# A change to a kernel

A Trainium2 kernel in Tile. Each change is traced through the code before it is run; then its result is given, and at the end why.

## The inputs

From the reference program:

~~~python
D_MODEL = 1024
BATCH = 1
SEQ = 512
DEPTH = 2
GRID_W = 64
CTX_LEN = 256
N_EVEN = (DEPTH + 1) // 2
N_ODD = DEPTH // 2
HEAD_DIM_A = 64
E_A = D_MODEL
HEADS_A = E_A // HEAD_DIM_A
E_B = D_MODEL
LORA_W = 64
LORA_A = 64
SHORT_CONV = 3
E_C = 2 * D_MODEL
CONF_CONV = 31
PROJ_EVEN = 4 * E_A + 4 * E_B
EVEN_SPLITS = [E_A, 2 * E_A, 3 * E_A, 4 * E_A, 4 * E_A + E_B, 4 * E_A + 2 * E_B, 4 * E_A + 3 * E_B]
RMS_EPS = 1e-6
LN_EPS = 1e-5
GN_EPS = 64e-5
kernel_name = "hybrid_rwkv7_shortconv_conformer_dit"
_drawn_inputs = setup_inputs
def setup_inputs(seed: int = 0) -> dict:
    key = jax.random.key(seed)
    ks = iter(jax.random.split(key, 40))
    nrm = lambda shape, s: jax.random.normal(next(ks), shape, jnp.float32) * s
    uni = lambda shape, lo, hi: jax.random.uniform(next(ks), shape, jnp.float32, lo, hi)
    D = D_MODEL
    return {
        "x": nrm((BATCH, SEQ, D), 1.0),
        "c": nrm((BATCH, D), 1.0),
        "ctx": nrm((BATCH, CTX_LEN, D), 1.0),
        "c_ctx": nrm((D,), 1.0),
        "mod_w": nrm((DEPTH, D, 3 * D), 0.5 * D ** -0.5),
        "mod_b": nrm((DEPTH, 3 * D), 0.01),
        "g_pre": 1.0 + nrm((DEPTH, D), 0.02),
        "g_post": 1.0 + nrm((DEPTH, D), 0.02),
        "ev_w_in": nrm((N_EVEN, D, PROJ_EVEN), D ** -0.5),
        "ev_w_out": nrm((N_EVEN, E_A + E_B, D), (E_A + E_B) ** -0.5),
        "ev_mu_rkv": uni((N_EVEN, 3, E_A), 0.0, 1.0),
        "ev_mu_wa": uni((N_EVEN, 2, D), 0.0, 1.0),
        "ev_w0": uni((N_EVEN, 2, E_A), -6.0, -0.5),
        "ev_w1": nrm((N_EVEN, 2, D, LORA_W), D ** -0.5),
        "ev_w2": nrm((N_EVEN, 2, LORA_W, E_A), 0.5 * LORA_W ** -0.5),
        "ev_a0": nrm((N_EVEN, 2, E_A), 0.1),
        "ev_a1": nrm((N_EVEN, 2, D, LORA_A), D ** -0.5),
        "ev_a2": nrm((N_EVEN, 2, LORA_A, E_A), 0.5 * LORA_A ** -0.5),
        "ev_k_k": 0.85 + nrm((N_EVEN, E_A), 0.05),
        "ev_k_a": 1.0 + nrm((N_EVEN, E_A), 0.05),
        "ev_r_k": nrm((N_EVEN, 2, HEADS_A, HEAD_DIM_A), 0.1),
        "ev_lnx_w": 1.0 + nrm((N_EVEN, E_A), 0.02),
        "ev_lnx_b": nrm((N_EVEN, E_A), 0.01),
        "ev_sc_w": nrm((N_EVEN, SHORT_CONV, E_B), SHORT_CONV ** -0.5),
        "od_w_in": nrm((N_ODD, D, 3 * E_C), D ** -0.5),
        "od_dw_w": nrm((N_ODD, CONF_CONV, E_C), CONF_CONV ** -0.5),
        "od_dw_b": nrm((N_ODD, E_C), 0.01),
        "od_ln_w": 1.0 + nrm((N_ODD, E_C), 0.02),
        "od_ln_b": nrm((N_ODD, E_C), 0.01),
        "od_w_out": nrm((N_ODD, E_C, D), E_C ** -0.5),
    }
def setup_inputs(seed=0):
    import zlib
    import numpy as np
    out = dict(_drawn_inputs(seed))
    spreads = {}
    factors = {'mod_b': 3.266,
     'g_pre': 3.867,
     'g_post': 6.965,
     'ev_mu_wa': 3.896,
     'ev_w1': 6.425,
     'ev_w2': 6.448,
     'ev_a0': 7.632,
     'ev_k_k': 22.088,
     'ev_k_a': 2.817,
     'ev_lnx_w': 200.0,
     'ev_lnx_b': 200.0,
     'od_dw_b': 8.0,
     'od_ln_w': 133.541,
     'od_ln_b': 200.0,
     'ctx': 3.237,
     'c_ctx': 7.036}
    for name, (base, spread) in spreads.items():
        noise = np.random.default_rng([zlib.crc32(name.encode()), seed]).standard_normal(out[name].shape)
        drawn = base * np.exp(spread * noise) if base else spread * noise
        out[name] = __import__('jax').numpy.asarray(drawn.astype(out[name].dtype))
    for name, factor in factors.items():
        out[name] = (out[name] * factor).astype(out[name].dtype)
    return out
~~~

## The kernel

This version passes the check below. Parts that the changes do not touch are left out, as marked.

~~~python
import math
from contextlib import ExitStack, nullcontext
import concourse.bass as bass
import concourse.tile as tile
from concourse import mybir
from concourse._compat import with_exitstack
F32 = mybir.dt.float32
F32R = mybir.dt.float32r
AF = mybir.ActivationFunctionType
ALU = mybir.AluOpType
PSUM = bass.MemoryType.PSUM
DRAM = bass.MemoryType.DRAM
P = 128
D = 1024
KT = 8
SEQ = 512
# ... lines 17 to 19 left out
CH = 64
NCTX = CTX // CH
NLAT = SEQ // CH
NCH = NCTX + NLAT
# ... lines 24 to 28 left out
HEAVY_AFTER = ((3, None, 3, 2), (5, None, None, None))
CONV_AFTER = (0, 2, 7, 6)
PA_ORDER = (((0, 0), (1, 1), (0, 1), (1, 0)),
            ((0, 1), (1, 0), (1, 1), (0, 0)))
HEAVY = ("VBOAN", "ANBV")
STAGE = ("OFPLSH", "OSPLHFC")
# ... lines 35 to 40 stand in the diff
GN_EPS = 64e-5
COLS = ([("c", 8), ("c_ctx", 8)],
        [("g_pre0", 8), ("mod_b0", 24), ("mu_wa", 16), ("mu_rkv", 24), ("w0", 16), ("a0", 16), ("k_k", 8)],
        [("k_a", 8), ("r_k", 16), ("lnx_w", 8), ("lnx_b", 8), ("sc_w", 24), ("mod_b1", 24), ("g_pre1", 8),
         ("g_post", 16)],
        [("ln_w", 16), ("ln_b", 16)])
@with_exitstack
def kernel_body(ctx: ExitStack, tc: tile.TileContext, I: dict, out: bass.AP):
    nc = tc.nc
    V, S, G, T = nc.vector, nc.scalar, nc.gpsimd, nc.tensor
    def mm(o, lhsT, rhs, start, stop):
        return T.matmul(o, lhsT, rhs, start=start, stop=stop)
    def mm3(o, ah, al, bh, bl, start, stop):
        T.matmul(o, ah, bh, start=start, stop=False)
        T.matmul(o, ah, bl, start=False, stop=False)
        T.matmul(o, al, bh, start=False, stop=stop)
# ... lines 57 to 60 left out
    ident = const("ident", [P, P])
# ... lines 62 to 65 left out
    nc.sync.dma_start(ident, I["ident"])
    colsrc = {
# ... lines 68 to 70 left out
        "lnx_w": I["ev_lnx_w"][0], "lnx_b": I["ev_lnx_b"][0], "sc_w": I["ev_sc_w"][0],
# ... lines 72 to 76 left out
    for gi, grp in enumerate(COLS):
        colt.append(const(f"cols{gi}", [P, sum(n for _, n in grp)]))
# ... lines 79 to 101 left out
    env = {"lo": V}
    def bank(name, tag):
        return ps.tile([P, 512], F32, tag=tag, name=name, bufs=2 if tag in ("at", "zo") else 1)
    def hilo(src, raw, hi, lo, eng=nc.sync):
        if eng:
            eng.dma_start(raw if len(src.shape) == 2 else raw.rearrange("p (k c) -> p k c", c=src.shape[2]), src)
        else:
            raw = src
        S.copy(hi, raw)
        env["lo"].tensor_tensor(out=lo, in0=raw, in1=hi, op=ALU.subtract)
        return hi, lo
    def outproj(m0, tags, ks, held, early=lambda k: (None, None, None)):
        acc = [[bank(f"o{m0 + m}{n}", tags[2 * m + n]) for n in range(2)] for m in range(2)]
        for k in ks:
# ... lines 116 to 131 left out
            for m in range(2):
                ms = slice(m * P, (m + 1) * P)
                for n in range(2):
                    ns = slice(n * 512, n * 512 + 512)
                    mm3(acc[m][n], yh[:, ms], yl[:, ms], wh[:, ns], wl[:, ns], k == ks[0], k == ks[-1])
        return acc
    l0, rs = ExitStack(), ExitStack()
    flip = {"mm": 0, "at": 0}
    I32 = mybir.dt.int32
    RMAGIC = float(0x5F3759DF - (1 << 22) - (1 << 31))
    def ps_mm(name):
        flip["mm"] ^= 1
        return ps.tile([P, 512], F32, tag=f"mm{flip['mm']}", name=name)
    def ps_at(name):
        return ps.tile([P, 512], F32, tag="at", name=name, bufs=2)
    cvp = l0.enter_context(tc.tile_pool(name="cvp", bufs=1, reuse_waits="tile"))
# ... lines 148 to 154 stand in the diff
    def w(tag, name, dt=F32):
        return wk.tile([P, SIZE.get(tag, 512)], dt, tag=tag, name=name, bufs=NBUF.get(tag, 1))
    def ch3(t, x=CH):
        return t.rearrange("p (c x) -> p c x", x=x)
    def small(name, shape):
# ... lines 160 to 164 left out
    ctr = small("ctr", [P, P])
    maskE = small("maskE", [P, 2, P])
    scm = small("scm", [P, NLAT * 66])
    sg = small("sg", [P, NLAT, 66])
    cx = small("cx", [P, NLAT, 66])
    Nt = small("Nt", [P, 16, 32])
    ss6 = small("ss6", [P, 16])
    lorl = [[cvp.tile([P, SEQ], F32R, tag=f"{t}{z}", name=f"{t}{z}") for z in range(2)] for t in ("tanhl", "xal")]
    hlat = tuple(hlp.tile([P, KT, SEQ], F32R, tag=t, name=t) for t in ("hlh", "hll"))
    E0 = w("E", "hctx", F32R).rearrange("p (a k c) -> p a k c", a=2, k=KT)
    hch, hcl = E0[:, 0], E0[:, 1]
# ... lines 176 to 183 stand in the diff
    def start():
        for gi, (grp, tag) in enumerate(zip(COLS, ("P", "kk", "kd", "a"))):
            rw = w(tag, f"rows{gi}")
            n_all = 0
            for nm, n in grp:
                src = colsrc[nm]
                while len(src.shape) > 1:
                    src = src.rearrange("a b -> (a b)" if len(src.shape) == 2 else "a b c -> (a b c)")
                nc.scalar.dma_start(rw[n_all : n_all + n, 0:P], src.rearrange("(a b) -> a b", b=P))
                n_all += n
            pt = ps_at(f"rowsT{gi}")
            T.transpose(pt[:, :n_all], rw[:n_all, 0:P], ident[:n_all, :n_all])
# ... lines 196 to 199 left out
        tokt = [w("AR", f"tok{j}") for j in range(6)]
# ... lines 201 to 204 left out
        mws = [E1[:, D * q : D * q + D] for q in range(4)] + [w("X", "mw4"), w("O", "mw5")]
        mp = ps.tile([P, 512], F32, tag="zo", name="mp", bufs=2)
        V.memset(mp, 0.0)
        for kt in range(KT):
            for b in range(2):
                mw = mws[(2 * kt + b) % 6]
                nc.sync.dma_start(mw, I["mod_w"][0, kt * P : (kt + 1) * P, b * D : b * D + D])
                for q in (2 * b, 2 * b + 1):
                    mm(mp[32 * q : 32 * q + 2, :], s2[:, kt, :], mw[:, q % 2 * 512 : q % 2 * 512 + 512],
                       kt == 0, kt == KT - 1)
        hp = [w(t, f"hp{k}") for k, t in enumerate(("UV", "UV", "BKt", "BKt", "BKt", "BKt", "BK", "BK"))]
        for j in range(6):
            rs = ss6[:, 8 + j : 9 + j]
            S.activation(hp[7], tokt[j], AF.Square, accum_out=ss6[:, j : j + 1])
            S.activation(rs, ss6[:, j : j + 1], AF.Sqrt, bias=epsr[:, 0:1], scale=1.0 / D)
            V.reciprocal(rs, rs)
            V.tensor_scalar(out=tokt[j], in0=tokt[j], scalar1=rs, scalar2=None, op0=ALU.mult)
# ... lines 222 to 224 left out
        for kt in range(KT):
            for (j0, nj, o0) in ((0, 2, 1), (2, 4, 259)):
                pt = ps_mm(f"xt{kt}_{j0}")
                for j in range(nj):
                    T.transpose(pt[:, j * P : (j + 1) * P], tokt[j0 + j][:, kt * P : (kt + 1) * P], ident)
                S.copy(hp[kt][:, o0 : o0 + nj * P], pt[:, : nj * P])
        mrow = E1[:, 0:512]
        V.tensor_copy(mrow[:, 0:256], mp[:, 0:256])
        S.copy(mrow[:, 256:512], mp[:, 256:512])
        mt = ps_at("mt")
        for j in range(4):
            T.transpose(mt[:, j * P : (j + 1) * P], mrow[:, j * P : (j + 1) * P], ident)
        V.tensor_tensor(out=modc0.rearrange("p (q j) b -> p q j b", q=4),
                        in0=mt.rearrange("p (j q x) -> p q j x", j=4, q=4)[:, :, :, 0:2],
                        in1=col("mod_b0", 0, 16).rearrange("p (q j) -> p q j", q=4).unsqueeze(3).to_broadcast([P, 4, 4, 2]),
                        op=ALU.add)
        V.scalar_tensor_tensor(out=gsc0, in0=modc0[:, 8:16, :], scalar=1.0,
                               in1=col("g_pre0", 0, 8).unsqueeze(2).to_broadcast([P, 8, 2]),
                               op0=ALU.add, op1=ALU.mult)
        for (z, n, d0) in ((1, CTX, 1), (0, SEQ, 259)):
            for kt in range(KT):
# ... lines 246 to 248 left out
                else:
                    V.tensor_scalar(out=hv, in0=hv, scalar1=gsc0[:, kt, z : z + 1],
                                    scalar2=modc0[:, kt, z : z + 1], op0=ALU.mult, op1=ALU.add)
                dh_, dl_ = (hch, hcl) if z else hlat
                S.copy(dh_[:, kt, :], hv)
                V.tensor_tensor(out=dl_[:, kt, :], in0=hv, in1=dh_[:, kt, :], op=ALU.subtract)
        V.tensor_scalar(out=omu, in0=col("mu_rkv", 0, 24), scalar1=-1.0, scalar2=1.0, op0=ALU.mult, op1=ALU.add)
        V.tensor_scalar(out=hmu, in0=col("mu_rkv", 0, 24), scalar1=0.5, scalar2=None, op0=ALU.mult)
        V.tensor_scalar(out=hka, in0=col("k_a", 0, 8), scalar1=0.5, scalar2=None, op0=ALU.mult)
        V.tensor_scalar(out=oka, in0=hka, scalar1=-1.0, scalar2=1.0, op0=ALU.mult, op1=ALU.add)
        ho = 0
        for nmh, nh in (("w0", 16), ("a0", 16), ("lnx_w", 8), ("lnx_b", 8), ("sc_w", 24)):
# ... lines 261 to 280 left out
    def lora(hp, w1):
        pwl, pal = (ps.tile([P, 512], F32, tag="zo", name=n, bufs=2) for n in ("pwl", "pal"))
# ... lines 283 to 297 left out
        for i, pl in enumerate((pwl, pal)):
# ... lines 299 to 301 left out
            for z in range(2):
                rows, hr, lr = (slice(64 * x, 64 * x + 64) for x in (z, i, 1 - i))
# ... lines 304 to 307 left out
    def w_half(src, name):
        raw = wp.tile([P, 512], F32, tag="wr", name="wr" + name, bufs=2)
        hi, lo = (wp.tile([P, 512], F32R, tag="w" + x, name=f"w{x}{name}", bufs=3) for x in "hl")
        return hilo(src, raw, hi, lo)
    def load_w(cb, name):
        lo_for(name)
        src = w_in[:, cb * P : (cb + 1) * P].rearrange("(k p) c -> p k c", p=P)
# ... lines 315 to 322 left out
        S.activation(res, pl, AF.Copy, scale=omu[:, j : j + 1])
        V.scalar_tensor_tensor(out=res[:, 1:n], in0=pl[:, 0 : n - 1], scalar=hmu[:, j : j + 1],
                               in1=res[:, 1:n], op0=ALU.mult, op1=ALU.add)
        V.scalar_tensor_tensor(out=res[:, 0 : n - 1], in0=pl[:, 1:n], scalar=hmu[:, j : j + 1],
                               in1=res[:, 0 : n - 1], op0=ALU.mult, op1=ALU.add)
# ... lines 328 to 347 left out
        st = state(False, b)
# ... lines 349 to 354 left out
        st = state(True, p)
# ... lines 356 to 369 left out
        V.tensor_scalar(out=y.bitcast(I32), in0=hx.bitcast(I32), scalar1=-0.5, scalar2=RMAGIC, op0=ALU.mult, op1=ALU.add)
# ... lines 371 to 374 left out
    def light(st, an=None):
# ... lines 376 to 381 left out
    def light0(st):
        lat, nm, parts = st["lat"], st["nm"], st["parts"]
        k_, r_ = st["k"], st.get("r")
        if lat:
# ... lines 386 to 393 left out
            for i in range(2):
                rows = slice(64 * i, 64 * i + 64)
# ... lines 396 to 403 left out
        def low_(i, z, name):
            pl = ps_at(name)
            if lat:
                rows = slice(64 * i, 64 * i + 64)
                mm(pl, lwh[:, i, z, :], lorl[i][z], True, False)
                mm(pl, lwl[rows, z, :], lorl[i][z][rows], False, True)
            else:
                rows = slice(64 * z, 64 * z + 64)
# ... lines 412 to 414 left out
        sq = w("tmp", "sq" + nm)
        for p, cs in parts:
            S.activation(sq[:, cs], k_[:, cs], AF.Square, scale=col("k_k", p))
        pl = ps_at("ss" + nm)
        mm(pl, blk, sq, True, True)
        ct = w("tmp", "rnc" + nm)
        V.transpose(ct, pl)
        rw = w("rnq", "rnq" + nm)
        rq, hx, ru = (rw[:, 16 * i : 16 * i + 16] for i in range(3))
        V.tensor_scalar(out=hx, in0=ct.rearrange("p (a b) -> p a b", b=32)[:, :, 0], scalar1=1e-24, scalar2=0.5,
                        op0=ALU.max, op1=ALU.mult)
        rsqrt(rq, hx, ru)
        rk = w("tmp", "rr" + nm)
        V.transpose(rk.rearrange("p (a b) -> p a b", b=32), rq.unsqueeze(2).to_broadcast([P, 16, 32]))
        kk = w("kk", "kk" + nm)
        for p, cs in parts:
            V.scalar_tensor_tensor(out=kk[:, cs], in0=k_[:, cs], scalar=col("k_k", p), in1=rk[:, cs],
                                   op0=ALU.mult, op1=ALU.mult)
        st["PC"], st["AR"], st["BK"] = [], [], []
        if lat:
            st["bon"] = bon = w("bon", "bon" + nm)
        st["kk"] = kk
    bufs = {}
    def buf(tag, st, z=0):
        key = (tag, st["lat"], st["p"] % 2, z)
        if key not in bufs:
            if tag == "E" and not st["lat"]:
                t = E1[:, st["p"] % 2 * 2 * D : st["p"] % 2 * 2 * D + 2 * D]
            else:
                t = w(tag, "%s%d%d%d" % key)
            bufs[key] = t.rearrange("p (h q x) -> p h q x", h=2, q=16) if tag == "E" else ch3(t, P)
        return bufs[key]
    def lightz(st, z):
        lat, nm, parts, low, kk = (st[x] for x in ("lat", "nm", "parts", "low", "kk"))
        k_, r_, bon = st["k"], st.get("r"), st.get("bon")
        pl = low(0, z, f"lw{nm}{z}")
        for p, cs in parts:
            S.activation(sg[:, cs.start // CH : cs.stop // CH, 1:65], ch3(pl[:, cs]), AF.Tanh,
                         bias=hc("w0", z * 8 + p), scale=0.5)
        S.activation(sg[:, :, 1:65], sg[:, :, 1:65], AF.Identity, bias=ones)
        pl = low(1, z, f"la{nm}{z}")
        a = w("a", f"a{nm}{z}")
        for p, cs in parts:
            S.activation(a[:, cs], pl[:, cs], AF.Tanh, bias=hc("a0", z * 8 + p), scale=0.5)
        cumf = w("P", f"P{nm}{z}")
        cum = ch3(cumf, 66)
        sgf = sg.rearrange("p c x -> p (c x)")
        V.tensor_tensor_scan(cumf, scm, sgf if z == 0 else sgf[:, ::-1], 0.0, ALU.mult, ALU.add)
        iP = ch3(w("tmp", f"iP{nm}{z}"))
        S.activation(iP, cum[:, :, 1:65], AF.Exp, scale=0.5 * KAPPA)
        S.activation(cumf, cumf, AF.Exp, scale=-0.5 * KAPPA)
        PC = w(f"PC{z}", f"PC{nm}{z}")
        S.copy(PC, cum[:, :, 64])
        st["PC"].append(PC)
        kd = w("kd", f"kd{nm}{z}")
        for p, cs in parts:
            V.tensor_scalar(out=kd[:, cs], in0=a[:, cs], scalar1=hka[:, p : p + 1], scalar2=oka[:, p : p + 1],
                            op0=ALU.mult, op1=ALU.add)
        V.tensor_tensor(out=kd, in0=kd, in1=k_, op=ALU.mult)
        if lat:
            p = st["p"]
            bt = w("tmp", "bt" + nm) if z else bon
            G.tensor_scalar(out=bt, in0=kd, scalar1=col("r_k", 8 * z + p), scalar2=None, op0=ALU.mult)
            if z:
                G.tensor_tensor(out=bon, in0=bon, in1=bt, op=ALU.add)
                G.tensor_tensor(out=bon, in0=bon, in1=r_, op=ALU.mult)
        V.scalar_tensor_tensor(out=a, in0=a, scalar=1.0, in1=kk, op0=ALU.add, op1=ALU.mult)
        AR = ch3(w("AR", f"AR{nm}{z}"), P)
        BK = ch3(w("BK", f"BK{nm}{z}"), P)
        kka, ba, kdc, Pr, iPr = ch3(kk), ch3(a), ch3(kd), cum, iP
        if z:
            Pr, iPr = Pr[:, ::-1, :], iP[:, ::-1, :]
            kka, ba = kka[:, :, ::-1], ba[:, :, ::-1]
        if not lat:
            for hs in (slice(0, 64), slice(64, 128)):
                V.memset(AR[hs, :, 64 - hs.start : 128 - hs.start], 0.0)
                V.scalar_tensor_tensor(out=AR[hs, :, hs], in0=kka[hs], scalar=-1.0, in1=Pr[hs, :, 0:CH],
                                       op0=ALU.mult, op1=ALU.mult)
        else:
            V.scalar_tensor_tensor(out=AR[:, :, 0:CH], in0=kka, scalar=-1.0, in1=Pr[:, :, 0:CH],
# ... lines 495 to 509 stand in the diff
            for gi, (z, g) in enumerate(PA_ORDER[lat]):
                with anchored(an, ha[gi]):
                    AR, BK = st["AR"][z], st["BK"][z]
                    u0 = z * NLAT + 4 * g
                    if not lat:
                        pa_ = ps_at(f"pa{nm}{z}{g}")
                        for c in range(4):
                            mm(pa_[:, c * P : c * P + P], BK[:, 4 * g + c, :], AR[:, 4 * g + c, :], True, True)
                        V.tensor_tensor(out=E[:, :, u0 : u0 + 4, :], in0=pa_.rearrange("p (c h x) -> p h c x", c=4, h=2),
                                        in1=maskE[:, z, 0:CH].unsqueeze(1).unsqueeze(1).to_broadcast([P, 2, 4, CH]),
                                        op=ALU.mult)
                        continue
                    pas = [ch3(ps_at(f"pa{nm}{z}{g}{h}"), P) for h in range(2)]
                    for c in range(4):
                        for h in range(2):
                            hs = slice(64 * h, 64 * h + 64)
                            mm(pas[h][:, c, :], BK[hs, 4 * g + c, :], AR[hs, 4 * g + c, :], True, True)
                    for h in range(2):
                        V.tensor_tensor(out=E[:, h, u0 : u0 + 4, :], in0=pas[h],
                                        in1=maskE[:, z : z + 1, :].to_broadcast([P, 4, P]), op=ALU.mult)
        def pb():
            for z, g in ((0, 0), (1, 1), (0, 1), (1, 0)):
                pb = ps_at(f"pb{nm}{z}{g}")
                for c in range(4):
# ... lines 534 to 549 stand in the diff
                pb = ps_at("pbon" + nm)
                mm(pb, blk, bon, True, True)
                V.scalar_tensor_tensor(out=bon, in0=pb, scalar=0.5, in1=v_, op0=ALU.mult, op1=ALU.mult)
        st["po"] = po
        for x in HEAVY[lat]:
            {"A": pa, "B": pb, "N": nt, "V": pv, "O": po}[x]()
    def solve(st):
        nm, E = st["nm"], st["E"]
        Xt = w("X", "X" + nm)
        X = Xt.rearrange("p (a b) -> p a b", b=32)
        Yt = w("Y", "Y" + nm)
        Y = Yt.rearrange("p (a b) -> p a b", b=16)
        tmp = w("xtmp", "xtmp" + nm)[:, 0:256]
        nc.sync.dma_start(Y, I["unit"])
        V.transpose(X.rearrange("p (r s) t -> p t r s", r=2),
                    Nt.rearrange("p q t -> p t q").unsqueeze(2).to_broadcast([P, 32, 2, 16]))
        for i in range(31, 0, -1):
            c0 = i // 2
            m = 16 - c0
            tv = tmp[:, : i * m].rearrange("p (a b) -> p a b", b=m)
            V.tensor_tensor(out=tv, in0=X[:, :i, i : i + 1].to_broadcast([P, i, m]),
                            in1=Y[:, i : i + 1, c0:].to_broadcast([P, i, m]), op=ALU.mult)
            V.tensor_tensor(out=Y[:, :i, c0:], in0=Y[:, :i, c0:], in1=tv, op=ALU.add)
        R1 = Nt
# ... lines 574 to 633 stand in the diff
        for j, z, c in jz:
            if i == 0:
                h_ = V.tensor_scalar(out=Hn[:, j, z, :], in0=u4[:, j, z, :], scalar1=pc(j, z, i), scalar2=None, op0=ALU.mult)
            else:
                h_ = V.scalar_tensor_tensor(out=Hn[:, j, z, :], in0=u4[:, j, z, :], scalar=pc(j, z, i),
# ... lines 639 to 645 stand in the diff
            st["HP"] = w("HP", f"HP{nm}_{i}").rearrange("p (j z x) -> p j z x", j=2, z=2)
            for j in range(2):
                for z in range(2):
                    S.activation(st["HP"][:, j, z, :], Hn[:, j, z, :], AF.Copy, scale=pc(j, z, i + 1))
    def scale_H(st, H, i):
        t = w("HP", f"HP{st['nm']}_{i}").rearrange("p (z x) -> p z x", z=2)
        for z in range(2):
            S.activation(t[:, z, :], H[:, z, :], AF.Copy, scale=st["PC"][z][:, i : i + 1])
        return t
    def chain_lat(st, i):
        nm, p = st["nm"], st["p"]
        UV, E, BKt, AR, PC = st["UV"], st["E"], st["BKt"], st["AR"], st["PC"]
        uh, nch = uhs[0], NLAT
        if i == 0:
            st["HP"] = scale_H(st, st["H"], 0)
# ... lines 661 to 715 stand in the diff
        proj(wt, pz, hlat)
        g = cvp.tile([P, SEQ], F32, tag="gz", name=f"g{nm}{p}")
        S.activation(g, pz, AF.Tanh, scale=0.5)
        V.scalar_tensor_tensor(out=g, in0=g, scalar=1.0, in1=pz, op0=ALU.add, op1=ALU.mult)
# ... lines 720 to 740 stand in the diff
        V.scalar_tensor_tensor(out=oT, in0=po, scalar=hc("lnx_w", p), in1=st["bon"], op0=ALU.mult, op1=ALU.add)
        V.scalar_tensor_tensor(out=oT, in0=oT, scalar=hc("lnx_b", p), in1=gz, op0=ALU.add, op1=ALU.mult)
        (nc.gpsimd if p == 7 else nc.sync).dma_start(ysp[p], oT)
    def fill(p):
        project(p, 0)
        gz = gate(p, 24, "za")
        nc.sync.dma_start(psp[p, 3], gz)
    def after(anchor):
        return tc.issue_after(anchor) if anchor is not None else nullcontext()
    def conv_branch(p, an=None):
# ... lines 751 to 756 left out
        S.copy(cg, pcg)
# ... lines 758 to 761 left out
        V.tensor_tensor(out=cx[:, :, 1:65], in0=ch3(pxb), in1=ch3(cg), op=ALU.mult)
        yb = cvp.tile([P, SEQ], F32, tag="yb", name=f"yb{p}")
        S.activation(ch3(yb), cx[:, :, 0:64], AF.Copy, scale=hc("sc_w", p))
        for j in (1, 2):
            V.scalar_tensor_tensor(out=ch3(yb), in0=cx[:, :, j : j + 64], scalar=hc("sc_w", 8 * j + p),
                                   in1=ch3(yb), op0=ALU.mult, op1=ALU.add)
# ... lines 768 to 771 left out
        V.tensor_tensor(out=yb, in0=pbg, in1=yb, op=ALU.mult)
# ... lines 773 to 778 left out
    first = hp, start_w1()
    lorc_ = w("bon", "lorc")
    lorc = [lorc_[:, 0:CTX], lorc_[:, CTX : 2 * CTX]]
    mac_ = w("O", "mac")
    mac = [mac_[:, 0:512], mac_[:, 512:1024]]
    mwr = [w("bon", f"mwr{i}") for i in range(2)]
    mu = {"n": 0}
    def modulate():
# ... lines 787 to 792 left out
        src = I["mod_w"][0, :, 2048 + c0 : 2560 + c0] if q == 0 else I["mod_w"][1, :, (q - 1) * D + c0 : (q - 1) * D + c0 + 512]
        for kt in range(KT):
            mw = mwr[kt % 2]
            nc.gpsimd.dma_start(mw, src[kt * P : (kt + 1) * P, :])
            G.tensor_scalar(out=mw if kt else acc, in0=mw, scalar1=s2[:, kt, 0:1], scalar2=None, op0=ALU.mult)
            if kt:
                G.tensor_tensor(out=acc, in0=acc, in1=mw, op=ALU.add)
    def modulated(u, anchor):
        if not 0 <= u < 8:
            return
        with after(anchor):
            mq = ps_at(f"mq{u}")
            for j in range(4):
                mm(mq[:, j : j + 1], mac[u % 2][:, j * P : (j + 1) * P], ones, True, True)
        q, j0 = u // 2, 4 * (u % 2)
        dst, bias = (gate0[:, j0 : j0 + 4], col("mod_b0", 16 + j0, 4)) if q == 0 else (
            modc1[:, 8 * q - 8 + j0 : 8 * q - 4 + j0], col("mod_b1", 8 * q - 8 + j0, 4))
        V.tensor_tensor(out=dst, in0=mq[:, 0:4], in1=bias, op=ALU.add)
        modulate()
    pt = {"n": 0}
    def point():
        for u, x in enumerate(MOD_POINT):
# ... lines 815 to 837 left out
    for s in range(12):
        st = sts[s]
# ... lines 840 to 849 left out
        for x in STAGE[s >= 4]:
# ... lines 851 to 865 left out
            elif x == "C":
                conv_branch(s - 3, st["anchor"])
                if s == 10:
                    rs.close()
                    op = rs.enter_context(tc.tile_pool(name="op", bufs=1, reuse_waits="tile", side="right"))
# ... lines 871 to 909 left out
    with ExitStack() as l1:
# ... lines 911 to 974 left out
        lq = rs.enter_context(tc.tile_pool(name="lq", bufs=1, reuse_waits="tile", side="right"))
# ... lines 976 to 985 left out
        V.tensor_tensor(out=dfl, in0=dfw, in1=dfh, op=ALU.subtract)
# ... lines 987 to 998 left out
        for n in range(4):
            ws = {}
            for part, tag in ((1, "wa"), (0, "wb")):
                for kt in range(0, KT, 2):
                    c0 = part * EC + n * 512
                    src = w1_in[kt * P : (kt + 2) * P, c0 : c0 + 512].rearrange("(a p) c -> p a c", p=P)
# ... lines 1005 to 1009 left out
            for m in range(4):
# ... lines 1011 to 1028 left out
                px = [bank(f"px{n}{m}{s}", "zo") for s in range(2)]
# ... lines 1030 to 1050 left out
        for j in range(16):
            pt = bank(f"at{j}", "at")
            for m in range(4):
                T.transpose(pt[:, m * P : (m + 1) * P], cres[m][j // 8][:, (j % 8) * P : (j % 8 + 1) * P], ident)
# ... lines 1055 to 1058 left out
            aT.append(t)
        ys = []
        for j in range(16):
            c0 = 2 * EC + j * P
            src = w1_in[:, c0 : c0 + P].rearrange("(k p) c -> p k c", p=P)
            pz = dense(f"pz{j}")
            wh, wl = split(src, f"wz{j}", "wz" if j else "wb")
            for kt in range(KT):
                ks = slice(kt * P, (kt + 1) * P)
# ... lines 1068 to 1073 left out
            S.copy(yh, zt)
            V.tensor_tensor(out=yl, in0=zt, in1=yh, op=ALU.subtract)
            ys.append((yh, yl))
# ... lines 1077 to 1084 left out
        for n in range(2):
            sl = slice(n * 512, n * 512 + 512)
            acc = [dense(f"f{n}{m}") if n == 0 else bank(f"f{n}{m}", ("at", "zo")[m // 2]) for m in range(4)]
            wf = {}
            def go(j, m):
                yh, yl = ys[j]
                ms = slice(m * P, (m + 1) * P)
                wh, wl = (t[:, (j % 2) * 512 : (j % 2) * 512 + 512] for t in wf[j // 2])
                mm3(acc[m], yh[:, ms], yl[:, ms], wh, wl, j == 0, j == 15)
            for j in range(16):
                if j % 2 == 0:
                    src = w2[j * P : (j + 2) * P, sl].rearrange("(a p) c -> p a c", p=P)
                    wf[j // 2] = split(src, f"wf{j}{n}", "wz")
# ... lines 1098 to 1100 left out
            for m in range(4):
# ... lines 1102 to 1104 left out
                t = lt("a", f"sq{m}{n}") if n else None
                junk = lt("pr", f"junk{m}{n}")
                S.activation(junk, acc[m], AF.Square, accum_out=ssq[:, n : n + 1])
                if n == 0:
                    V.tensor_tensor(out=sv, in0=acc[m], in1=gn, op=ALU.mult)
                    V.tensor_scalar(out=ssq[:, 2:3], in0=ssq[:, 0:1], scalar1=1.0 / D, scalar2=RMS_EPS,
                                    op0=ALU.mult, op1=ALU.add)
# ... lines 1112 to 1115 left out
                for q, u in enumerate((sv, t)):
                    xo = xres[m][:, q * 512 : q * 512 + 512]
                    V.scalar_tensor_tensor(out=xo, in0=u, scalar=ssq[:, 3:4], in1=xo, op0=ALU.mult, op1=ALU.add)
                    (nc.sync, nc.scalar)[q].dma_start(out[0, m * P : (m + 1) * P, q * 512 : q * 512 + 512], xo)
    rs.close()
def _consts():
    import numpy as np
    f = np.float32
    ident = np.eye(P, dtype=f)
    blk = np.zeros((P, P), f)
    blk[:64, :64] = 1
    blk[64:, 64:] = 1
    i = np.arange(64)[:, None]
    j = np.arange(64)[None, :]
    m = np.zeros((P, 2, P), f)
    for half in range(2):
# ... lines 1132 to 1141 stand in the diff
    unit = (np.arange(32)[None, :, None] == 2 * np.arange(16)[None, None, :] + lane % 32 // 16).astype(f)
    n = NDFT
    t = np.arange(64)
    q = np.arange(31)
    fwd = np.zeros((NPROD, 64))
# ... lines 1147 to 1164 left out
    return {"ident": ident, "blk": blk, "ctr": ident - blk / f(64), "maskE": m, "scm": scm, "unit": unit,
            "dfw": np.concatenate([fwd.T, fwd.T], 0).astype(f), "dft": ker.T.astype(f).copy(),
            "dbe": dbe.astype(f), "dinv": inv.T.astype(f).copy()}
_INS = ["x", "c", "ctx", "c_ctx", "mod_w", "mod_b", "g_pre", "g_post", "ev_w_in", "ev_w_out", "ev_mu_rkv",
        "ev_mu_wa", "ev_w0", "ev_w1", "ev_w2", "ev_a0", "ev_a1", "ev_a2", "ev_k_k", "ev_k_a", "ev_r_k",
        "ev_lnx_w", "ev_lnx_b", "ev_sc_w", "od_w_in", "od_dw_w", "od_dw_b", "od_ln_w", "od_ln_b", "od_w_out"]
def kernel(**inputs):
    import numpy as _np
    import concourse.bacc as _bacc
# ... lines 1174 to 1180 stand in the diff
    for name, a in every.items():
        a = _np.ascontiguousarray(a)
        arrays[f"in_{name}_dram"] = a
        aps[name] = nc.dram_tensor(f"in_{name}_dram", a.shape, _mybir.dt.from_np(a.dtype), kind="ExternalInput").ap()
    out = nc.dram_tensor("out_0_dram", (1, SEQ, D), F32, kind="ExternalOutput").ap()
# ... lines 1186 to 1189 left out
~~~

## The check

Each version is built for the chip and then run in the instruction-level simulator with its race detector on. The run must end, and the outputs must be finite and agree with the reference within bounds. A version can fail by a data race, a semaphore race, a deadlock, NaN or inf, wrong values, a read of memory that it has not written, or a refusal by the build. The simulator fills memory that was never written with NaN and refuses most reads of bytes that still belong to an earlier tile. Tile gives a tile its slot at its first write; tiles of one tag take their slots in the order in which the code first writes them, while other ready work may be reordered; a deadlock over slots is found when the kernel is built.

## Change 1, to the kernel above

~~~diff
--- before.py
+++ after.py
@@ -35,6 +35,7 @@
 MOD_POINT = (0, 1, 2, 3, 6, 8, 12, 12)
 FILL_R = (0, 0, 2, 3, 4, 4, 4, 4)
 FILL_Z = (0, 1, 1, 1, 3, 3, 3, 3)
+ZR = (slice(0, 64), slice(64, 128))
 KAPPA = math.exp(-0.5)
 RMS_EPS = 1e-6
 LN_EPS = 1e-5
@@ -148,7 +149,7 @@
     hlp = rs.enter_context(tc.tile_pool(name="hlp", bufs=1, reuse_waits="tile", side="right"))
     wp = rs.enter_context(tc.tile_pool(name="wp", bufs=2, reuse_waits="tile", side="right"))
     wk = l0.enter_context(tc.tile_pool(name="wk", bufs=1, reuse_waits="tile"))
-    NBUF = {"tmp": 3, "bon": 3, "AR": 6, "BK": 2, "BKt": 4, "UV": 2, "E": 2, "PC0": 4, "PC1": 4, "rnq": 2,
+    NBUF = {"tmp": 3, "bon": 3, "AR": 6, "BK": 2, "BKt": 4, "UV": 4, "E": 2, "PC0": 4, "PC1": 4, "rnq": 2,
             "H": 2}
     SIZE = {"AR": D, "BK": D, "BKt": D, "UV": D, "O": D, "X": D, "E": 4 * D, "P": 528, "H": 256, "HP": 256,
             "h0": 256, "lw": 256, "PC0": 8, "PC1": 8, "rnq": 48, "xtmp": 256}
@@ -176,8 +177,7 @@
     E1 = w("E", "ectx")
     G.memset(sg[:, :, 0:66:65], 0.0)
     uhs = [ps.tile([P, 512], F32, tag=f"uh{i}", name=f"uh{i}") for i in range(2)]
-    for u in uhs:
-        V.memset(u, 0.0)
+    V.memset(uhs[0], 0.0)
     half = {}
     def hc(nmh, j):
         return hcol[:, half[nmh] + j : half[nmh] + j + 1]
@@ -495,15 +495,17 @@
                                    op0=ALU.mult, op1=ALU.mult)
             Pi = Pr[:, :, 1:65]
             V.tensor_tensor(out=AR[:, :, CH:], in0=ch3(r_), in1=Pi[:, :, ::-1] if z else Pi, op=ALU.mult)
-        V.scalar_tensor_tensor(out=BK[:, :, 0:CH], in0=ba, scalar=0.5, in1=iPr, op0=ALU.mult, op1=ALU.mult)
-        V.tensor_tensor(out=BK[:, :, CH:], in0=kdc, in1=iPr[:, :, ::-1] if z else iPr, op=ALU.mult)
+        V.scalar_tensor_tensor(out=BK[:, :, ZR[z]], in0=ba, scalar=0.5, in1=iPr, op0=ALU.mult, op1=ALU.mult)
+        V.tensor_tensor(out=BK[:, :, ZR[1 - z]], in0=kdc, in1=iPr[:, :, ::-1] if z else iPr, op=ALU.mult)
         st["AR"].append(AR)
         st["BK"].append(BK)
+    def hq(t, rs):
+        return t[rs].rearrange("p (h c) x -> p h c x", h=2)
     def heavy(st, an=None):
         ha = (None,) * 4 if an is None else HEAVY_AFTER[an["lat"]]
         lat, nm = st["lat"], st["nm"]
         v_ = st["v"]
-        UV = buf("UV", st)
+        UV = [buf("UV", st, z) for z in range(2)]
         E = buf("E", st)
         st["UV"], st["E"], st["BKt"] = UV, E, [buf("BKt", st, z) for z in range(2)]
         def pa():
@@ -534,16 +536,19 @@
                     st["last"] = T.transpose(pb[:, c * P : (c + 1) * P], st["BK"][z][:, 4 * g + c, :], ident).ins
                 S.copy(st["BKt"][z][:, 4 * g : 4 * g + 4, :], ch3(pb, P))
         def nt():
-            for h in range(2):
+            for z in range(2):
                 for b in range(2):
-                    bs = slice(32 * b, 32 * b + 32)
-                    S.copy(Nt[64 * h + 32 * b : 64 * h + 32 * b + 32], E[bs, h, :, bs])
+                    rs = slice(64 * z + 32 * b, 64 * z + 32 * b + 32)
+                    S.copy(hq(Nt, rs), E[rs, :, z * NLAT : (z + 1) * NLAT, 32 * b : 32 * b + 32])
         def pv():
             for g in range(2):
                 pv = ps_at(f"pv{nm}{g}")
                 for c in range(4):
-                    mm(pv[64:128, c * P : (c + 1) * P], v_[:, (4 * g + c) * CH : (4 * g + c + 1) * CH], ctr, True, True)
-                S.copy(UV[64:128, 4 * g : 4 * g + 4, :], pv[64:128].rearrange("p (c x) -> p c x", x=P))
+                    for z in range(2):
+                        mm(pv[ZR[1 - z], c * P : (c + 1) * P], v_[:, (4 * g + c) * CH : (4 * g + c + 1) * CH], ctr,
+                           True, True)
+                for z in range(2):
+                    S.copy(UV[z][ZR[1 - z], 4 * g : 4 * g + 4, :], ch3(pv[ZR[1 - z]], P))
         def po():
             if lat:
                 bon = st["bon"]
@@ -574,60 +579,59 @@
         R2 = Yt.rearrange("p (a b) -> p a b", b=32)
         V.transpose(R1.rearrange("p q (c r) -> p c r q", r=2), Y.rearrange("p (a b) c -> p c a b", a=2))
         V.transpose(R2, R1)
-        Gs = N12 = Xt[:, 0:512].rearrange("p (a b) -> p a b", b=32)
-        S.copy(N12[64:96], E[0:32, 1, :, 32:64])
-        for h in range(2):
+        Gs = Xt[:, 0:512].rearrange("p (a b) -> p a b", b=32)
+        for z in range(2):
             for b in range(2):
-                bs = slice(32 * b, 32 * b + 32)
-                S.copy(E[bs, h, :, bs], R1[64 * h + 32 * b : 64 * h + 32 * b + 32])
+                rs = slice(64 * z + 32 * b, 64 * z + 32 * b + 32)
+                S.copy(E[rs, :, z * NLAT : (z + 1) * NLAT, 32 * b : 32 * b + 32], hq(R1, rs))
         pg = px = uhs[1]
-        for h in range(2):
-            r1, r2 = slice(64 * h, 64 * h + 32), slice(64 * h + 32, 64 * h + 64)
-            for q in range(16):
-                lh = N12[64:96, q, :] if h else E[0:32, 0, q, 32:64]
-                mm(pg[r2, q * 32 : q * 32 + 32], lh, R2[r1, q, :], True, True)
-            S.copy(Gs[r2], ch3(pg[r2], 32))
-        for h in range(2):
-            r1, r2 = slice(64 * h, 64 * h + 32), slice(64 * h + 32, 64 * h + 64)
-            for q in range(16):
-                mm(px[r1, q * 32 : q * 32 + 32], Gs[r2, q, :], R1[r2, q, :], True, True)
-            S.copy(E[0:32, h, :, 32:64], ch3(px[r1], 32))
-    def two(t, ca, cb):
-        lo, hi = min(ca, cb), max(ca, cb)
-        return t[:, lo : hi + 1 : hi - lo, :]
+        top = [slice(64 * z, 64 * z + 32) for z in range(2)]
+        low = [slice(64 * z + 32, 64 * z + 64) for z in range(2)]
+        for q in range(16):
+            for z in range(2):
+                mm(pg[low[z], q * 32 : q * 32 + 32], E[top[z], q // 8, z * NLAT + q % 8, 32:64], R2[top[z], q, :],
+                   True, True)
+        for z in range(2):
+            S.copy(Gs[low[z]], ch3(pg[low[z]], 32))
+        for q in range(16):
+            for z in range(2):
+                mm(px[top[z], q * 32 : q * 32 + 32], Gs[low[z], q, :], R1[low[z], q, :], True, True)
+        for z in range(2):
+            S.copy(E[top[z], :, z * NLAT : (z + 1) * NLAT, 32:64], hq(ch3(px, 32), top[z]))
     def chain_ctx(st, i):
         UV, E, BKt, AR, PC = (st[x] for x in ("UV", "E", "BKt", "AR", "PC"))
         nm, b, uh, H = st["nm"], st["p"], uhs[0], st.get("H")
         Hn = w("H", f"H{nm}_{i}").rearrange("p (j z x) -> p j z x", j=2, z=2)
         st["H"] = Hn
         zo = ps.tile([P, 512], F32, tag="zo", name=f"zo{nm}_{i}", bufs=2)
-        z4 = zo.rearrange("p (j z x) -> p j z x", j=2, z=2)
         jz = [(j, z, 4 * j + (3 - i if z else i)) for j in range(2) for z in range(2)]
-        for j, z, c in jz:
-            first, last = j == 0 and z == 0, j == 1 and z == 1
+        def at(t, rows, j, h):
+            return t[rows, j * P + CH * h : j * P + CH * h + CH]
+        for j in range(2):
             for h in range(2):
-                hs = slice(64 * h, 64 * h + 64)
-                if i:
-                    mm(z4[0:64, j, z, hs], AR[z][:, c, hs], H[:, j, z, :], first and h == 0, False)
-                e_ = mm(z4[0:64, j, z, hs], E[64:128, h, z * NLAT + c, :], UV[64:128, c, hs],
-                   i == 0 and first and h == 0, last and h == 1)
-        Zs = cx.rearrange("p c x -> p (c x)")[0:64, 0:512]
-        S.copy(Zs, zo[0:64])
-        Z4 = Zs.rearrange("p (j z x) -> p j z x", j=2, z=2)
-        for j, z, c in jz:
+                for z in range(2):
+                    c = jz[2 * j + z][2]
+                    e_ = mm(at(zo, ZR[z], j, h), E[ZR[1 - z], h, z * NLAT + c, :], UV[z][ZR[1 - z], c, ZR[h]],
+                            j == 0 and h == 0, i == 0 and j == 1 and h == 1)
+        if i:
+            for j in range(2):
+                for h in range(2):
+                    for z in range(2):
+                        c = jz[2 * j + z][2]
+                        mm(at(zo, ZR[z], j, h), AR[z][:, c, ZR[h]], H[:, j, z, :], False, j == 1 and h == 1)
+        Zs, uz = cx.rearrange("p c x -> p (c x)")[:, 0:256], zo[:, 256:512]
+        S.copy(Zs, zo[:, 0:256])
+        for j in range(2):
             for h in range(2):
-                hs = slice(64 * h, 64 * h + 64)
-                mm(z4[64:128, j, z, hs], E[0:64, h, z * NLAT + c, :], Z4[:, j, z, hs], True, True)
-        src = z4[64:128]
-        if i >= 2:
-            src = src[:, :, ::-1, :]
-        lo, hi = min(i, 3 - i), max(i, 3 - i)
-        u_ = S.copy(UV[0:64].rearrange("p (j c) x -> p j c x", j=2)[:, :, lo : hi + 1 : hi - lo, :], src)
+                for z in range(2):
+                    mm(at(uz, ZR[z], j, h), E[ZR[z], h, z * NLAT + jz[2 * j + z][2], :], at(Zs, ZR[z], j, h), True, True)
+        for z in range(2):
+            u_ = S.copy(UV[z][ZR[z]].rearrange("p (j c) x -> p j c x", j=2)[:, :, 3 - i if z else i, :],
+                        ch3(uz[ZR[z]], P))
         u4 = uh[:, 0:256].rearrange("p (j z x) -> p j z x", j=2, z=2)
         for j, z, c in jz:
             for h in range(2):
-                hs = slice(64 * h, 64 * h + 64)
-                mm(u4[hs, j, z, :], BKt[z][:, c, hs], UV[:, c, hs], True, True)
+                mm(u4[ZR[h], j, z, :], BKt[z][:, c, ZR[h]], UV[z][:, c, ZR[h]], True, True)
         def pc(j, z, i):
             q = 4 * (1 - j if z else j) + i
             return PC[z][:, q : q + 1]
@@ -639,7 +643,7 @@
                                        in1=st["HP"][:, j, z, :], op0=ALU.mult, op1=ALU.add)
         st.setdefault("anc", []).append([e_.ins, u_.ins, h_.ins])
         if i == NCTX - 1:
-            for hs in (slice(0, 64), slice(64, 128)):
+            for hs in ZR:
                 for j in range(2):
                     nc.sync.dma_start(h0d[2 * b + j, hs, :, hs], Hn[hs, j])
         else:
@@ -661,55 +665,45 @@
             st["O"] = buf("O", {"lat": True, "p": 0})
         H, HP = st["H"], st["HP"]
         cs = (i, nch - 1 - i)
+        O = st["O"]
         zo = ps.tile([P, 2, P], F32, tag="zo", name=f"zo{nm}_{i}", bufs=2)
+        hz = [(h, z) for h in range(2) for z in range(2)]
+        for h, z in hz:
+            m0_ = mm(zo[ZR[z], 0, ZR[h]], E[ZR[1 - z], h, z * nch + cs[z], 0:CH], UV[z][ZR[1 - z], cs[z], ZR[h]],
+                     h == 0, False)
+        st.setdefault("anchor", []).append(m0_.ins)
         for z in range(2):
-            c = cs[z]
-            m_ = mm(zo[:, z, :], AR[z][:, c, :], H[:, z, :], z == 0, False)
-            if z == 0:
-                st.setdefault("anchor", []).append(m_.ins)
-                m0_ = m_
-            for h in range(2):
-                mm(zo[0:64, z, 64 * h : 64 * h + 64], E[64:128, h, z * nch + c, 0:CH],
-                   UV[64:128, c, 64 * h : 64 * h + 64], False, z == 1 and h == 1)
-        Zs = st["O"][0:64, 2 * (i % 2) : 2 * (i % 2) + 2, :]
-        S.copy(Zs, zo[0:64])
+            mm(zo[ZR[z], 0, :], AR[z][:, cs[z], 0:CH], H[:, z, :], False, True)
+        Zs = O[:, 4 + i % 2, :]
+        S.copy(Zs, zo[:, 0, :])
+        for h, z in hz:
+            mm(uh[ZR[z], ZR[h]], E[ZR[z], h, z * nch + cs[z], 0:CH], Zs[ZR[z], ZR[h]], True, True)
         for z in range(2):
-            for h in range(2):
-                mm(uh[0:64, z * P + 64 * h : z * P + 64 * h + 64], E[0:64, h, z * nch + cs[z], 0:CH],
-                   Zs[:, z, 64 * h : 64 * h + 64], True, True)
-        uv = uh[0:64, 0:256].rearrange("p (z x) -> p z x", x=P)
-        if cs[1] < cs[0]:
-            uv = uv[:, ::-1, :]
-        u_ = S.copy(two(UV[0:64], *cs), uv)
+            mm(zo[ZR[z], 1, :], AR[z][:, cs[z], CH:], H[:, z, :], True, False)
+        for z in range(2):
+            u_ = S.copy(UV[z][ZR[z], cs[z], :], uh[ZR[z], 0:P])
         h_ = None
         if i < nch - 1:
             for z in range(2):
-                c = cs[z]
                 for h in range(2):
-                    hs = slice(64 * h, 64 * h + 64)
-                    o = 256 + z * P + 64 * h
-                    mm(uh[hs, o : o + 64], BKt[z][:, c, hs], UV[:, c, hs], True, True)
+                    o = 256 + z * P + h * CH
+                    mm(uh[ZR[h], o : o + CH], BKt[z][:, cs[z], ZR[h]], UV[z][:, cs[z], ZR[h]], True, True)
             Hn = w("H", f"H{nm}_{i}").rearrange("p (z x) -> p z x", z=2)
             for z in range(2):
                 h_ = V.scalar_tensor_tensor(out=Hn[:, z, :], in0=uh[:, 256 + z * P : 256 + (z + 1) * P],
-                                       scalar=PC[z][:, i : i + 1], in1=HP[:, z, :], op0=ALU.mult, op1=ALU.add)
+                                            scalar=PC[z][:, i : i + 1], in1=HP[:, z, :], op0=ALU.mult, op1=ALU.add)
             st["H"] = Hn
             if i < nch - 2:
                 st["HP"] = scale_H(st, Hn, i + 1)
         st.setdefault("anc", []).append([x.ins for x in (m0_, u_, h_) if x is not None])
-        for z in range(2):
-            c = cs[z]
-            for h in range(2):
-                hs = slice(64 * h, 64 * h + 64)
-                mm(zo[64:128, z, hs], E[:, h, z * nch + c, CH:], UV[:, c, hs], False, z == 1 and h == 1)
-        src = zo[64:128]
-        if cs[1] < cs[0]:
-            src = src[:, ::-1, :]
-        dst = two(st["O"][64:128], *cs)
+        for h, z in hz:
+            mm(zo[ZR[z], 1, ZR[h]], E[:, h, z * nch + cs[z], CH:], UV[z][:, cs[z], ZR[h]], False, h == 1)
         if i < nch // 2:
-            S.copy(dst, src)
+            for z in range(2):
+                S.copy(O[ZR[1 - z], i, :], zo[ZR[z], 1, :])
         else:
-            V.tensor_tensor(out=dst, in0=src, in1=dst, op=ALU.add)
+            o = O[:, nch - 1 - i, :]
+            V.tensor_tensor(out=o, in0=zo[:, 1, :], in1=o, op=ALU.add)
     def gate(p, cb, nm):
         wt = load_w(cb + p, f"{nm}{p}")
         pz = ps_mm(f"p{nm}{p}")
@@ -720,21 +714,19 @@
         return g
     def finish(st):
         p, Osb = st["p"], st["O"]
-        O3 = Osb[64:128].rearrange("p c (h x) -> p (c h) x", x=CH)
+        O2 = Osb[:, 0:4, :]
+        O3 = O2.rearrange("p c (h x) -> p (c h) x", x=CH)
         sq = w("tmp", f"osq{p}")
         rw = wk.tile([P, 32], F32, tag="orq", name=f"orq{p}")
-        rq = wk.tile([P, 16], F32, tag="orr", name=f"orr{p}")
-        for b in range(2):
-            S.activation(sq[64 * b : 64 * b + 64], O3[:, 8 * b : 8 * b + 8, :], AF.Square)
+        S.activation(sq, O2.rearrange("p c x -> p (c x)"), AF.Square)
         V.tensor_reduce(rw[:, 0:8], ch3(sq), mybir.AxisListType.X, ALU.add)
         V.tensor_scalar(out=rw[:, 0:8], in0=rw[:, 0:8], scalar1=0.5 / CH, scalar2=0.5 * GN_EPS, op0=ALU.mult, op1=ALU.add)
         rsqrt(rw[:, 8:16], rw[:, 0:8], rw[:, 16:24])
-        for b in range(2):
-            S.copy(rq[64:128, 8 * b : 8 * b + 8], rw[64 * b : 64 * b + 64, 8:16])
-        V.tensor_tensor(out=O3, in0=O3, in1=rq[64:128, 0:16].unsqueeze(2).to_broadcast([64, 16, CH]), op=ALU.mult)
+        V.tensor_tensor(out=O3, in0=O3, in1=rw[:, 8:16].unsqueeze(2).to_broadcast([P, 8, CH]), op=ALU.mult)
         po = ps.tile([P, 512], F32, tag="zo", name=f"po{p}", bufs=2)
-        for c in range(NLAT):
-            T.transpose(po[:, c * CH : (c + 1) * CH], Osb[64:128, c, :], ident[64:128, 64:128])
+        for c in range(4):
+            for r, t in ((ZR[1], c), (ZR[0], 7 - c)):
+                T.transpose(po[:, t * CH : (t + 1) * CH], Osb[r, c, :], ident[r, r])
         gz = w("tmp", f"gz{p}")
         nc.sync.dma_start(gz, psp[p, 3])
         oT = st["bon"]
@@ -1132,10 +1124,10 @@
         r = slice(64 * half, 64 * half + 64)
         m[r, 0, :64] = i < j
         m[r, 0, 64:] = i <= j
-    m[:64, 1, :64] = i < j
-    m[:64, 1, 64:] = 63 - i >= j
-    m[64:, 1, :64] = i > 63 - j
-    m[64:, 1, 64:] = i >= j
+    m[64:, 1, :64] = i < j
+    m[64:, 1, 64:] = 63 - i >= j
+    m[:64, 1, :64] = i > 63 - j
+    m[:64, 1, 64:] = i >= j
     scm = np.ones((P, NLAT * 66), f)
     scm[:, ::66] = 0
     lane = np.arange(P)[:, None, None]
@@ -1174,7 +1166,7 @@
     import concourse.tile as _tile
     from concourse import mybir as _mybir
     from concourse.bass_utils import run_bass_kernel_spmd as _run
-    nc = _bacc.Bacc("TRN2", target_bir_lowering=False, num_devices=1)
+    nc = _bacc.Bacc("TRN2", target_bir_lowering=False, num_devices=1, dynamic_dma_scratch_size=8192)
     arrays, aps = {}, {}
     every = {name: _np.ascontiguousarray(inputs[name]) for name in _INS}
     every.update(_consts())
~~~

### Trace

1. Hunks in order.
- `ZR`: partition halves 0:64 and 64:128.
- `NBUF["UV"]` goes from 2 to 4.
- The memset of `uhs[1]` is removed.
- `lightz`: for z=1 the column halves of `BK` swap.
- `hq` is added; `UV` becomes one tile per z.
- `nt`, `pv`: indexed by z; `pv` fills both PSUM halves.
- `solve`: `N12` is gone; the matmuls into `uhs[1]` interleave z.
- `chain_ctx`, `chain_lat`: new layouts of `zo`, `uh`, `Zs`, `O`; new start flags.
- `finish`: reads `Osb[:, 0:4, :]`, drops `rq`, transposes from both halves.
- `maskE`: row halves swap for z=1.
- `dynamic_dma_scratch_size=8192`.

2. Space and slots. Two more `UV` slots cost 2×4 KiB = 8 KiB. The Trainium skill, "SBUF — State Buffer", gives a 16 KiB descriptor scratch, so 8192 bytes frees 8 KiB. Tag `orr` also goes, so the net is not growth. Keys `(tag, lat, p%2, z)` give four context and four latent tiles, the pattern of `BKt` with 4 slots. Whether the smaller ring holds the gpsimd DMAs (128 rows each in `modulate`) is not settled by the printed lines.

3. Layout of `E`. `pa` takes `BK` as lhsT, so output rows follow `BK` columns. For z=1 the b rows land at 64:128 and the k rows at 0:64. The masks move the same way: `m[64:, 1, :64] = i < j`. `pb` transposes `BK`, so `BKt[z]` has b on `ZR[z]`. `UV[z]` holds U on `ZR[z]` and V on `ZR[1 - z]`, which match in `mm(..., BKt[z][:, c, ZR[h]], UV[z][:, c, ZR[h]], ...)`. `nt` at z=1, b=1 copies `E[96:128, :, 8:16, 32:64]` into `hq(Nt, 96:128)`, shape [32,2,8,32] on both sides, with q = 8h+c. `solve` reads `E[top[z], q // 8, z * NLAT + q % 8, 32:64]`, the same q.

4. The removed memset. Does anything read unwritten bytes of `uhs[1]`? The matmuls write `pg[32:64]` and `pg[96:128]` over q=0..15, columns 0:512, and the copies read `pg[low[z]]` only. `px[0:32]` and `px[64:96]` are likewise written in full before `hq(ch3(px, 32), top[z])`. Every matmul has start True. In printed code the bank is read only where written. `uhs[0]` keeps its memset, which `chain_lat` needs for the off-diagonal blocks of `uh[:, 256:512]`.

5. `pv`. Both z matmuls use lhsT `v_` on partitions 0:128, one row tile, and write disjoint partition halves. All 512 columns are written on both halves before the copies.

6. Row tiles in `solve`. The Trainium skill, "PSUM — Partial Sum Buffer", warns that different row tiles may not write one bank at once, with the measured collision on bank × quadrant. First loop: z=0 has rows 0:32 and writes quadrant 1; z=1 has rows 64:96 and writes quadrant 3. Second loop: rows 32:64 write quadrant 0, rows 96:128 write quadrant 2. Each quadrant has one row tile, and the `Gs` copy stands between the loops.

7. `chain_lat` flags. The first loop writes `zo[ZR[z], 0, ZR[h]]` in order (h,z) = (0,0),(0,1),(1,0),(1,1), with start at h=0. Each start clears bits on its own two quadrants; h=1 finds clear bits and overwrites. `mm(zo[ZR[z], 0, :], AR[z][:, cs[z], 0:CH], H[:, z, :], False, True)` adds. The copy to `Zs` follows. Then `zo[ZR[z], 1, :]` starts anew, clearing bits of region 0, already evacuated. The last loop adds on the set columns 128:256. The sums are right.

8. `chain_lat` row tiles. For z=0 the first matmuls have operand rows 64:128 and write quadrants 0-1. The `AR` matmul has rows 0:128 and adds onto the same bytes, directly behind them. The removed code also followed a 128-row matmul with a 64-row one in one bank, but the deciding fact is that these are two tiling modes, not two disjoint row tiles of one mode. Matmuls complete in program order by the Trainium skill, "TensorE: Matmul & The Clock Gate". Into `uh`, z=0 uses rows 0:64 for quadrants 0-1 and z=1 rows 64:128 for quadrants 2-3, which are disjoint outputs.

9. `chain_ctx`. At i=0 there are no `AR` matmuls. Rows `ZR[1 - z]` write `zo[ZR[z], 0:256]`; then rows `ZR[z]` write `uz = zo[:, 256:512]`, the same bank and quadrants from the other row tile. Can they overlap? The second set reads `at(Zs, ...)`, written by `S.copy(Zs, zo[:, 0:256])`, which waits for all of the first set. That data chain orders them. Flags: start at j=0, h=0 per z; the stop is at the last (j,h), or in the `AR` loop for i≥1. The copy to `UV[z][ZR[z]]` at chunk `3 - i if z else i` matches `jz`: i=1, z=1 gives c=2 and 6.

10. `O` layout. `Zs = O[:, 4 + i % 2, :]` uses slots 4 and 5; results use slots 0..3, so they do not overlap. For i<4, `O[64:128, i]` gets z=0 chunk i and `O[0:64, i]` gets z=1 chunk 7-i. At i=4, `o = O[:, 3, :]`: `zo[0:64, 1]` is z=0 chunk 4 and meets `O[0:64, 3]`, chunk 4; `zo[64:128, 1]` is z=1 chunk 3 and meets chunk 3. At i=7 slot 0 pairs chunks 7 and 0 correctly. The add has one PSUM and one SBUF input, both starting at partition 0.

11. `finish`, norm. `sq` is [128,512], `ch3(sq)` is [128,8,64], and `O3` is [128,8,64] in the same (c h) order, scaled by `rw[:, 8:16]`. Both SBUF inputs start at partition 0.

12. `finish`, transposes. `po` is one bank, [128,512]. The loop runs: c=0, `Osb[64:128, 0]` with `ident[64:128, 64:128]` into columns 0:64; then `Osb[0:64, 0]` with `ident[0:64, 0:64]` into columns 448:512; c=1, rows 64:128 into 64:128; and so on to c=3, rows 0:64 into 256:320. The chunk mapping agrees with step 10. Each output covers all 128 partitions, so all four quadrants of the bank. The operands alternate between row tile 64 and row tile 0, two disjoint 64-row tiles. Before the change all eight used rows 64:128. Does anything separate neighbours? Columns are disjoint, so no data dependency exists; all inputs are ready after the single `V.tensor_tensor(out=O3, ...)`; no other engine's instruction lies between. Queue order alone remains, and row tiles run concurrently in the array. This is the case of the warning in step 6: two row tiles writing one bank × quadrant, unsynchronised.

13. Weighing. Space, indices, flags and unwritten reads close in steps 2 to 11, with the scratch size as a small open point. The transposes of step 12 alternate row tiles into the single bank `po` with nothing ordering them, on every schedule, at the first `finish`. The forecast is a PSUM bank conflict reported as a data race; a refusal at build for the same pair is the lesser possibility.

Verdict before the run: it fails with a data race (chance of passing: 14 in 100).

### Result

The version failed with a data race.

~~~text
PsumBankConflict: PSUM bank conflict (core 0): PE WRITE(po0_5847) and the earlier PE WRITE(po0_5847) both use PSUM bank 5, partitions 0-31, and nothing orders them: the earlier instruction is PE instruction #2865 and engine PE is only synchronized with PE instructions through #2843. PSUM collision: two Tensor Engine matmuls from different row tiles (stationary operands at SBUF partitions 64 and 0, tiling mode 64x128) write the same PSUM bank quadrant (partitions 0-127 and 0-127) without ordering. The PE array runs different row tiles of one tiling mode concurrently; on trn2 this is NRT error 1004 (PSUM_COLLISION) at 4 or more fp32 columns per matmul and silently wrong sums at 1-2 columns.
Prior Instruction I-5848 :  PE Matmult wait:S[DVE_49]>=1017 out=[dt.float32@po0_5847_set:[[512, 128], [1, 64]]] in=[dt.float32@ident_60_set+8256:[[128, 64], [1, 64]], dt.float32@O100_5249_set+65536:[[1024, 64], [1, 128]]] start_tensor_calc=True stop_tensor_calc=True is_transpose=True tile_size=(64, 128) tile_position=(64, 0) 
Current Instruction I-5849 :  PE Matmult out=[dt.float32@po0_5847_set+448:[[512, 128], [1, 64]]] in=[dt.float32@ident_60_set:[[128, 64], [1, 64]], dt.float32@O100_5249_set:[[1024, 64], [1, 128]]] start_tensor_calc=True stop_tensor_calc=True is_transpose=True tile_size=(64, 128) tile_position=(0, 0) 
~~~

## Trying a fix

Step 12 found this fault. The pair at I-5848 and I-5849 is c=0 in `finish`: operands from partitions 64 and 0 (64x128) write `po0_5847` columns 0 and 448, bank 5, all quadrants. PE is synchronized only through #2843, before #2865. One row tile must do all eight writes.

~~~diff
--- before.py
+++ after.py
@@ -727,5 +727,5 @@
         for c in range(4):
             for r, t in ((ZR[1], c), (ZR[0], 7 - c)):
-                T.transpose(po[:, t * CH : (t + 1) * CH], Osb[r, c, :], ident[r, r])
+                mm(po[:, t * CH : (t + 1) * CH], Osb[:, c, :], ident[:, r], True, True)
         gz = w("tmp", f"gz{p}")
         nc.sync.dma_start(gz, psp[p, 3])
~~~

Each product now contracts all 128 partitions, so the bank has a single row tile and queue order suffices. `ident[:, r]` is one only on the wanted half and zero elsewhere, giving the same [128, 64] block at the same columns. Slots 0 to 3 of `O` are written on both halves, so no NaN enters. Each start clears bits only, and nothing accumulates. The smaller scratch and unprinted later lines remain the risk, a modest one. Chance of passing: 88 in 100.

The patched version passed the check.

The run confirms the patch as a cure in the simulator; the patched version was not run on a chip. Eight writes, their columns and their order stay, and no wait is added. Given up are the transpose mode and the two 64-row tiles: each product now takes all 128 rows. The cause's "One row tile must do all eight writes" is too strong: a separate bank for each row tile, or a wait or an explicit drain between neighbours, would also do.

## Why change 1 failed

The rule is the one that step 6 takes from the PSUM page: different row tiles may not write one bank at once, and software must synchronise them; the measured collision is per bank × quadrant. The original kernel was protected because all eight transposes used `Osb[64:128, c, :]`, a single row tile.

A chip would be harmed: with 64 fp32 columns per transpose, above the threshold of four, page and message both give error 1004 (not run).

The trace in hindsight. The forecast was right, and step 12 decided it. The result removes step 13's lesser possibility, a refusal at build. The patched version differs from the failing one only in `finish`, so for the simulator it settles the scratch size left open in step 2, the removed memset of step 4, and the row-tile patterns of steps 6, 8 and 9; on the chip these are not run. Step 4 covered printed readers of `uhs[1]` only.

To carry over. When a change makes matmuls or transposes take operands from different row ranges, list each one's row tile, PSUM bank and quadrants. Two disjoint row tiles of one tiling mode that write one bank × quadrant need a wait or an explicit drain between them, or else one row tile for both or separate banks or quadrants; disjoint columns and queue order are not enough.
